# Two-layer modulated transformer: attention, gated linear attention, Fourier mixing, feed-forward

A Trainium2 kernel in Tile, and a series of changes to it. Each change is traced through the code, then its result is given.

The kernel runs two layers over 1024 latent and 256 context tokens, with each float32 operand of a `gemm` split into a high and a low float32r part so that three matmuls form one product. Generators for projection, attention and gated linear attention are interleaved by `weave`, which always resumes the stream with the smallest share of its stated total; that fixes the order in which instructions are written. Intermediate rows such as `gq`, `gk`, `q` and `mix` go through DRAM tiles, and SBUF and PSUM tiles rotate through slots per tag. Tile derives the semaphores from the written order, and the `emitted` set makes `gla` yield until the last `gq` (or, without `need`, `gk`) rows it reads have been written in code. In PSUM, `S` takes three banks for scores, `mm` two for accumulators and `t` three for transposes and small products.

## The inputs

The reference program's inputs, by name, type and shape:

~~~text
x: float32 [1, 1024, 1024]
c: float32 [1, 1024]
ctx: float32 [1, 256, 1024]
c_ctx: float32 [1024]
w_mod: float32 [2, 1024, 6144]
b_mod: float32 [2, 6144]
g_norm1: float32 [2, 1024]
w_in: float32 [2, 1024, 2080]
q_norm_g: float32 [2, 64]
k_norm_g: float32 [2, 64]
attn_sink: float32 [2, 8]
w_fourier: float32 [2, 4, 64, 64]
gla_w_gate_f: float32 [2, 16, 256]
gla_b_gate_f: float32 [2, 256]
gla_w_gate_b: float32 [2, 16, 256]
gla_b_gate_b: float32 [2, 256]
gla_norm_g: float32 [2, 64]
w_out: float32 [2, 1024, 1024]
g_norm2: float32 [2, 1024]
w_ffn_in: float32 [2, 1024, 5632]
w_ffn_out: float32 [2, 2816, 1024]
~~~

## The kernel

This version passes the check below. Parts that the changes do not touch are left out, as marked.

~~~python
from contextlib import ExitStack
import numpy as np
import concourse.bass as bass
import concourse.tile as tile
from concourse import mybir
F32 = mybir.dt.float32
F32R = mybir.dt.float32r
BF16 = mybir.dt.bfloat16
U8 = mybir.dt.uint8
ACTF = mybir.ActivationFunctionType
ALU = mybir.AluOpType
AX = mybir.AxisListType
KT = 8
NL = 1024
NC = 256
DEPTH = 2
FT = 22
FB = 2
EPS = 1e-6
NEG = -1e30
class Prog:
    def __init__(self, tc, es, args, opts):
        self.tc = tc
        self.nc = tc.nc
        self.es = es
        self.__dict__.update(args)
        self.o = opts
        self.uid = 0
    def mark(self, name):
        if "marks" in self.o:
            self.o["marks"].append((self.nc.next_id(), name))
    def pool(self, name, **kw):
        return self.es.enter_context(self.tc.tile_pool(name=name, **kw))
    def order(self, after, before):
        self.tc.add_manual_dep(
            after, before.name,
            mybir.DependencyInfo(mybir.DependencyClass.NoSync, mybir.DependencyReason.DATA), reason="order")
    def t(self, pool, shape, dt, tag, bufs=None):
        self.uid += 1
        return pool.tile(shape, dt, tag=tag, name=f"{tag}_{self.uid}", bufs=bufs)
    def weave(self, *streams):
        st = [[g, float(total), 0.0, name] for name, g, total in streams]
        while st:
            s = min(st, key=lambda z: z[2] / z[1])
            self.mark(s[3])
            try:
                d = next(s[0])
                if d == 0:
                    s[2] = max([s[2]] + [z[2] / z[1] * s[1] for z in st if z is not s]) + 1e-6
                s[2] += d
            except StopIteration:
                st.remove(s)
    def chain(self, *gens):
        for g in gens:
            yield from g
    def run(self):
        tc, nc = self.tc, self.nc
        self.cp = self.pool("const", bufs=1)
        self.dp = self.pool("scr", bufs=1, space=bass.MemoryType.DRAM)
        self.wp = self.pool("ring", bufs=2)
        self.bp = self.pool("base", bufs=2)
        self.tp = self.pool("tmp", bufs=2)
        self.ps = self.pool("ps", bufs=2, space=bass.MemoryType.PSUM)
        self.S = self.ps.tile([128, 1536], F32, tag="s", name="S", bufs=1)
        self.si = 0
        self.act_set = nc.scalar.preload_act_table_set("natural_log_exp_and_others").ins
        self.mods = {}
        self.emitted = set()
        self.dram = {}
        self.xsrc = self.xT
        self.xcsrc = self.ctxT
        self.startup()
        for l in range(DEPTH):
            self.layer(l)
    def mm_ps(self, n=512):
        return self.t(self.ps, [128, 512], F32, "mm", 2)[:, :n]
    def t_ps(self, n=512):
        return self.t(self.ps, [128, 512], F32, "t", 3)[:, :n]
    def load_w(self, src, n=1024):
        nc = self.nc
        raw = self.t(self.wp, [128, 1024], F32, "raw", 2)[:, :n]
        nc.sync.dma_start(raw, src)
        hi = self.t(self.wp, [128, 1024], F32R, "wh", 3)[:, :n]
        lo = self.t(self.wp, [128, 1024], F32R, "wl", 3)[:, :n]
        self.split(raw, hi, lo)
        return hi, lo
    def split(self, raw, hi, lo):
        self.nc.scalar.copy(hi, raw)
        self.nc.vector.tensor_tensor(lo, raw, hi.bitcast(F32), ALU.subtract)
    def mm3(self, ps, wh, wl, xh, xl, start, stop):
        mm = self.nc.tensor.matmul
        mm(ps, wh, xh, start=start, stop=False)
        mm(ps, wh, xl, start=False, stop=False)
        mm(ps, wl, xh, start=False, stop=stop)
    def gemm(self, ps, w, act):
        wh, wl = w
        for k in range(KT):
            xh, xl = act(k)
            self.mm3(ps, wh[:, k * 128:(k + 1) * 128], wl[:, k * 128:(k + 1) * 128], xh, xl, k == 0, k == KT - 1)
    def consts(self, pool):
        nc, cp = self.nc, self.cp
        self.ident = cp.tile([128, 128], F32, name="ident")
        nc.sync.dma_start(self.ident[:], self.cst[:, 0:128])
        self.onesbd = cp.tile([128, 128], F32, name="onesbd")
        nc.sync.dma_start(self.onesbd[:], self.cst[:, 896:1024])
        st = self.t(pool, [128, 512], F32, "ct", 2)
        nc.sync.dma_start(st[:], self.cst[:, 128:640])
        self.identb = cp.tile([128, 128], BF16, name="identb")
        nc.vector.tensor_copy(self.identb[:], self.ident[:])
        self.maskl = cp.tile([128, 128], BF16, name="maskl")
        nc.vector.tensor_copy(self.maskl[:], st[:, 0:128])
        self.maskr = cp.tile([128, 128], BF16, name="maskr")
        nc.vector.tensor_copy(self.maskr[:], st[:, 128:256])
        self.glam = []
        for i in range(2):
            m = cp.tile([128, 2, 128], U8, name=f"glam{i}")
            nc.vector.tensor_copy(m[:], st[:, 256 + i * 128:384 + i * 128].unsqueeze(1).to_broadcast([128, 2, 128]))
            self.glam.append(m)
        st = self.t(pool, [128, 512], F32, "ct", 2)
        nc.sync.dma_start(st[:], self.cst[:, 1024:1536])
        self.scanm = cp.tile([128, 512], BF16, name="scanm")
        nc.vector.tensor_copy(self.scanm[:], st[:])
        self.abuf = []
        for d in "fb":
            a = cp.tile([128, 256], F32, name=f"abuf{d}")
            nc.gpsimd.memset(a[:], 0.0)
            self.abuf.append(a)
        self.sfin = cp.tile([128, 4, 64], F32, name="sfin")
        self.qkg_sb = cp.tile([128, 2, 2], F32, name="qkg_sb")
        nc.sync.dma_start(self.qkg_sb[:], self.qkg)
        self.nqkg = cp.tile([128, 2, 2], F32, name="nqkg")
        nc.vector.tensor_scalar(self.nqkg[:, :, 0:1], self.qkg_sb[:, :, 0:1], -0.125, None, ALU.mult)
        nc.vector.tensor_scalar(self.nqkg[:, :, 1:2], self.qkg_sb[:, :, 1:2], -1.0, None, ALU.mult)
        self.sink_sb = cp.tile([128, 2, 8], F32, name="sink_sb")
        nc.sync.dma_start(self.sink_sb[:].rearrange("p a b -> p (a b)"), self.sink.to_broadcast([128, 16]))
        self.nsink = cp.tile([128, 2, 8], F32, name="nsink")
        nc.vector.tensor_scalar(self.nsink[:], self.sink_sb[:], -1.0, None, ALU.mult)
        self.bg_sb = cp.tile([128, 2, 4], F32, name="bg_sb")
        nc.sync.dma_start(self.bg_sb[:], self.bg)
        self.nglg = cp.tile([128, 2], F32, name="nglg")
        nc.sync.dma_start(self.nglg[:], self.glg)
        nc.vector.tensor_scalar(self.nglg[:], self.nglg[:], -1.0, None, ALU.mult)
    def layer_consts(self, l):
        nc, cp = self.nc, self.cp
# ... lines 145 to 160 left out
    def startup(self):
        nc, tc = self.nc, self.tc
        self.one1 = self.cp.tile([128, 1], F32, name="one1")
        nc.vector.memset(self.one1[:], 1.0)
        self.eps1 = self.cp.tile([128, 1], F32, name="eps1")
        nc.vector.memset(self.eps1[:], EPS)
        self.ones = self.cp.tile([128, 128], F32, name="ones")
        nc.vector.memset(self.ones[:], 1.0)
        self.bmod_sb = self.cp.tile([128, DEPTH, 48], F32, name="bmod_sb")
        self.gn_sb = self.cp.tile([128, DEPTH, 2, 8], F32, name="gn_sb")
        self.csd = {}
        with tc.tile_pool(name="pre", bufs=2, reuse_waits="tile") as pp:
            cs = {}
            for s, src in (("c", self.c_ctx), ("l", self.c)):
                cs[s] = self.csilu(pp, s, src)
            self.mark("mod")
            with tc.tile_pool(name="pre2", bufs=2, reuse_waits="tile") as p2:
                rows = []
                for j in range(16):
                    raw = self.t(p2, [128, 1024], F32, "wm", 12)
                    nc.sync.dma_start(raw[:], self.wmodT[0, j])
                    rows.append(raw)
                    self.mod_row(0, "c", j, raw, cs, pp)
                nc.sync.dma_start(self.bmod_sb[:], self.bmod)
                nc.sync.dma_start(self.gn_sb[:], self.gn)
                self.mod_fin(0, "c", 0)
                self.consts(pp)
                p0 = tc.cur_priority
                tc.cur_priority = p0 + 150
                for j in range(16):
                    self.mod_row(0, "l", j, rows[j], cs, pp)
                self.mod_fin(0, "l", 0)
                tc.cur_priority = p0 + 1200
                for j in range(16, 48):
                    raw = self.t(pp, [128, 1024], F32, "wm2", 3)
                    nc.sync.dma_start(raw[:], self.wmodT[0, j])
                    for s in "cl":
                        self.mod_row(0, s, j, raw, cs, pp)
                self.mod_fin(0, "c", 1)
                self.mod_fin(0, "l", 1)
                tc.cur_priority = p0
    def csilu(self, pool, s, src):
        nc = self.nc
        c = self.t(pool, [128, 1024], F32, "cs", 2)
        e = self.t(self.wp, [128, 1024], F32, "raw", 2)
        nc.sync.dma_start(c[:], src.to_broadcast([128, 1024]))
        nc.scalar.activation(e[:], c[:], ACTF.Abs)
        nc.scalar.activation(e[:], e[:], ACTF.Exp, scale=-1.0)
        nc.scalar.activation(e[:], e[:], ACTF.Ln, bias=self.one1[:])
        nc.vector.scalar_tensor_tensor(e[:], c[:], 0.0, e[:], ALU.min, ALU.subtract)
        nc.scalar.activation(e[:], e[:], ACTF.Exp)
        nc.vector.tensor_tensor(c[:], c[:], e[:], ALU.mult)
        self.csd[s] = self.dp.tile([1, 1024], F32, name=f"cs_{s}")
        nc.sync.dma_start(self.csd[s][:], c[0:1, :])
        return c
    def mod_row(self, l, s, j, raw, cs, pool=None):
        if (l, s) not in self.mods:
            self.mods[l, s] = self.cp.tile([128, 48], F32, name=f"mod_{l}{s}")
        junk = self.t(pool or self.tp, [128, 1024], BF16, f"junk{s}" if pool else "na", 1)
        self.nc.vector.tensor_tensor_reduce(
            out=junk[:], in0=raw[:], in1=cs[s][:], op0=ALU.mult, op1=ALU.add,
            scale=1.0, scalar=0.0, accum_out=self.mods[l, s][:, j:j + 1])
    def mod_fin(self, l, s, third):
        nc = self.nc
        m = self.mods[l, s]
        j0, j1 = (0, 16) if third == 0 else (16, 48)
        nc.vector.tensor_tensor(m[:, j0:j1], m[:, j0:j1], self.bmod_sb[:, l, j0:j1], ALU.add)
        for which, base in ((0, 0), (1, 24)):
            if (which == 0) != (third == 0):
                continue
            a = self.cp.tile([128, 8], F32, name=f"a_{l}{s}{which}")
            nc.vector.scalar_tensor_tensor(
                a[:], m[:, base + 8:base + 16], 1.0, self.gn_sb[:, l, which, :], ALU.add, ALU.mult)
            nc.vector.tensor_scalar(a[:], a[:], -1.0, None, ALU.mult)
            self.mods[l, s, which] = (a, m[:, base:base + 8], m[:, base + 16:base + 24])
    def neg_rstd(self, ps, width, y0, a):
        nc = self.nc
        i = nc.scalar.activation(y0, ps, ACTF.Ln, bias=self.eps1[:], scale=1.0 / width)
        self.order(i.ins, self.act_set)
        nc.scalar.activation(y0, y0, ACTF.Exp, scale=-0.5)
        nc.scalar.activation(a, y0, ACTF.Square, scale=float(np.sqrt(0.5 / width)))
        nc.vector.scalar_tensor_tensor(a, ps, width * EPS, a, ALU.add, ALU.mult)
        nc.vector.scalar_tensor_tensor(a, a, 1.5, y0, ALU.subtract, ALU.mult)
        return a
    def streamed(self, src, t0, n):
        def get(k):
            x = self.t(self.tp, [128, 512], F32, "nx", 3)[:, :n]
            self.nc.sync.dma_start(x, src[:, k, t0:t0 + n])
            return x
        return get
    def resident(self, x, n):
        def get(k):
            return x(k)
        return get
    def norm_stats(self, x, n, own):
        nc = self.nc
        acc = self.t(self.tp, [128, 512], F32, "nacc", 1)[:, :n]
        for k in range(KT):
            xk = x(k)
            if k == 0:
                nc.scalar.activation(acc, xk, ACTF.Square)
            else:
                sq = xk if own else self.t(self.tp, [128, 512], F32, "nx", 3)[:, :n]
                nc.scalar.activation(sq, xk, ACTF.Square)
                nc.vector.tensor_tensor(acc, acc, sq, ALU.add)
        ps = self.mm_ps(n)
        nc.tensor.matmul(ps, self.ones[:], acc, start=True, stop=True)
        a2 = self.t(self.tp, [128, 512], F32, "na", 1)[:, :n]
        return self.neg_rstd(ps, 1024.0, acc, a2)
    def norm_apply(self, x, n, nr, a, sh, out, own):
        nc = self.nc
        for k in range(KT):
            hh, hl = out(k)
            xk = x(k)
            t = xk if own else self.t(self.tp, [128, 512], F32, "nx", 3)[:, :n]
            nc.vector.scalar_tensor_tensor(t, xk, a[:, k:k + 1], nr, ALU.mult, ALU.mult)
            nc.scalar.activation(hh, t, ACTF.Identity, bias=sh[:, k:k + 1])
            nc.vector.scalar_tensor_tensor(hl, t, sh[:, k:k + 1], hh.bitcast(F32), ALU.add, ALU.subtract)
    def act_tiles(self, pool, tag, bufs, kp, n):
        hh = [self.t(pool, [128, kp, n], F32R, tag, bufs) for _ in range(KT // kp)]
        hl = [self.t(pool, [128, kp, n], F32R, tag, bufs) for _ in range(KT // kp)]
        return lambda k: (hh[k // kp][:, k % kp, :], hl[k // kp][:, k % kp, :])
    def layer(self, l):
        nc, tc = self.nc, self.tc
        need = l < DEPTH - 1
        self.layer_consts(l)
        with tc.tile_pool(name=f"mix{l}", bufs=2, reuse_waits="tile") as mp:
            self.mp = mp
            self.P0 = self.t(mp, [128, 640], F32, "P", 4)
            self.kdl = self.t(mp, [128, 2, 2, NL], F32R, "kdl", 1)
            self.kdc = self.t(mp, [128, 2, 2, NC], F32R, "kdc", 1)
            self.vgl = self.t(mp, [128, 8, 384], F32, "vgl", 1)
            self.vgc = self.t(mp, [128, 2, 384], F32, "vgc", 1)
            self.zl = self.t(mp, [96, NL], F32R, "zl", 1)
            self.zc = self.t(mp, [96, NC], F32R, "zc", 1)
            for s, n in (("l", NL), ("c", NC)):
                nb = n // 128
                for nm, shp in (("gq", [2, 128, n]), ("gk", [2, 128, n]), ("sr", [2, 128, n]), ("u", [2, 128, n]),
                                ("q", [nb, 128, 8, 128]), ("mix", [128, 8, n])):
                    self.dram[s, nm] = self.dp.tile(shp, F32, name=f"{nm}_{s}{l}")
            if l == 0:
                self.weave((f"projc{l}", self.project(l, "c", 0, NC, True), 1))
                self.weave((f"proj0_{l}", self.project(l, "l", 0, 512), 92),
                           (f"ctxmix{l}", self.chain(self.gla(l, "c", True), self.attend(l, "c", 0),
                                                     self.attend(l, "c", 1), self.fnet_ctx(l)), 45))
                self.weave((f"proj1_{l}", self.project(l, "l", 512, 512), 92),
                           (f"att{l}", self.chain(*[self.attend(l, "l", i) for i in range(3)]), 55))
                self.weave((f"att{l}", self.chain(*[self.attend(l, "l", i) for i in range(3, 8)]), 90),
                           (f"gla{l}", self.gla(l, "l", True), 60))
                self.weave((f"fft{l}", self.fnet_lat(l), 1))
                self.weave((f"cffn{l}", self.out_ffn_ctx(l), 1))
            else:
                self.weave((f"proj0_{l}", self.project(l, "l", 0, 512, act=self.next_act), 92))
                self.weave((f"projc{l}", self.project(l, "c", 0, NC, False), 1))
                self.weave((f"proj1_{l}", self.project(l, "l", 512, 512), 92),
                           (f"gla{l}", self.chain(self.gla(l, "c", False), self.gla(l, "l", True)), 70),
                           (f"att{l}", self.chain(*[self.attend(l, "l", i) for i in range(3)]), 55))
                self.weave((f"att{l}", self.chain(*[self.attend(l, "l", i) for i in range(3, 8)]), 90))
                self.weave((f"fft{l}", self.fnet_lat(l), 1))
        self.out_ffn_lat(l)
    def project(self, l, s, t0, n, full=True, act=None):
# ... lines 322 to 367 left out
        if lat:
            rope = self.t(self.bp, [128, 2, 512], F32, "XC", 2)
            nc.sync.dma_start(rope[:], self.rope[:, :, t0:t0 + n])
        else:
            rope = None
        mp = self.mp
        for nm, m, j in tiles:
            w = self.load_w(self.wfm[l, m].rearrange("p a b -> p (a b)"))
            ps = self.mm_ps(n)
            self.gemm(ps, w, act)
            yield 5.1 * n / 512
            if nm in ("q", "k"):
                self.qk(l, s, nm, j, ps, t0, n, rope)
            elif nm == "gr":
                raw = self.t(mp, [128, 512], F32, "pa", 2)[:, :n]
                e = self.t(mp, [128, 512], F32, "pb", 1)[:, :n]
                nc.scalar.copy(raw, ps)
                nc.scalar.activation(e, ps, ACTF.Abs)
                self.silu_tail(raw, e)
                nc.vector.tensor_tensor(raw, raw, e, ALU.mult)
                nc.sync.dma_start(self.dram[s, "sr"][j, :, t0:t0 + n], raw)
            else:
                raw = self.t(mp, [128, 512], F32, "pa", 2)[:, :n]
                nc.scalar.copy(raw, ps)
                nc.sync.dma_start(self.dram[s, nm][j, :, t0:t0 + n], raw)
            self.emitted.add((l, s, nm, j, t0 + n))
    def silu_tail(self, raw, e):
        nc = self.nc
        nc.scalar.activation(e, e, ACTF.Exp, scale=-1.0)
        nc.scalar.activation(e, e, ACTF.Ln, bias=self.one1[:])
        nc.vector.scalar_tensor_tensor(e, raw, 0.0, e, ALU.min, ALU.subtract)
        nc.scalar.activation(e, e, ACTF.Exp)
    def qk(self, l, s, nm, j, ps, t0, n, rope):
        nc, mp = self.nc, self.mp
        raw = self.t(mp, [128, 512], F32, "pa", 2)[:, :n]
        nc.scalar.copy(raw, ps)
        sq = self.t(mp, [128, 512], F32, "pb", 1)[:, :n]
        nc.scalar.activation(sq, ps, ACTF.Square)
        ms = self.t_ps(n)
        nc.tensor.matmul(ms, self.onesbd[:], sq, start=True, stop=True)
        a = self.t(mp, [128, 512], F32, "pc", 1)[:, :n]
        nr = self.neg_rstd(ms, 64.0, sq, a)
        g = self.nqkg[:, l, 0:1] if nm == "q" else self.nqkg[:, l, 1:2]
        nc.vector.scalar_tensor_tensor(raw, raw, g, nr, ALU.mult, ALU.mult)
        if rope is not None:
            nc.vector.stream_shuffle(sq, raw, mask=[(i + 16) % 32 for i in range(32)])
            nc.vector.tensor_tensor(a, raw, rope[:, 0, :], ALU.mult)
            nc.gpsimd.tensor_tensor(sq, sq, rope[:, 1, :], ALU.mult)
            nc.vector.tensor_tensor(raw, a, sq, ALU.add)
        hi = self.t(mp, [128, 512], F32R, "qh", 1)[:, :n]
        lo = self.t(mp, [128, 512], F32R, "ql", 1)[:, :n]
        self.split(raw, hi, lo)
        if nm == "q":
# ... lines 421 to 428 left out
        else:
            kd = self.kdl if s == "l" else self.kdc
            for kv in range(2):
                for hl_, src in ((0, hi), (1, lo)):
                    for half in range(2):
                        nc.sync.dma_start(
                            kd[half * 64:half * 64 + 64, kv, hl_, t0:t0 + n].bitcast(F32),
                            src[kv * 64:kv * 64 + 64, :].bitcast(F32))
    def attend(self, l, s, i):
        nc, mp = self.nc, self.mp
        lat = s == "l"
        if lat:
            lo, hi = max(0, i - 1), min(8, i + 2)
        else:
            lo, hi = 0, 0
# ... lines 444 to 447 left out
        for g in range(2):
            qb = self.t(mp, [128, 4, 128], F32R, "qld", 2)
            nc.sync.dma_start(qb[:].bitcast(F32), self.dram[s, "q"][i, :, g * 4:g * 4 + 4, :])
            sums = self.t(self.tp, [128, 4], F32, "sums", 2)
            nm = self.t(self.tp, [128, 4], F32, "nm", 2)
            pl = []
            for hh in range(4):
                h = g * 4 + hh
                if self.si == 0:
                    c0, l0 = 512, 512 - w
                    sall = self.S[:, l0:768]
                else:
                    c0, l0 = 768, 1024
                    sall = self.S[:, 768:1024 + w]
                off_l, off_c = l0 - min(l0, c0), c0 - min(l0, c0)
                self.si ^= 1
                sc = self.S[:, c0:c0 + 256]
                loc = self.S[:, l0:l0 + w]
                q = qb[:, hh, :]
                nc.tensor.matmul(sc, q, self.kdc[:, g, 0, :], start=True, stop=False)
                nc.tensor.matmul(sc, q, self.kdc[:, g, 1, :], start=False, stop=True)
                if lat:
                    nc.tensor.matmul(loc, q, self.kdl[:, g, 0, lo * 128:hi * 128], start=True, stop=False)
                    masks = []
                    if i > 0:
                        masks.append((0, self.maskl))
                    if i < 7:
                        masks.append((w - 128, self.maskr))
                    nc.tensor.matmul(loc, q, self.kdl[:, g, 1, lo * 128:hi * 128], start=False, stop=False)
                    for mi, (off, mk) in enumerate(masks):
                        nc.tensor.matmul(loc[:, off:off + 128], self.identb[:], mk[:], start=False,
                                         stop=mi == len(masks) - 1)
                mx = self.t(self.tp, [128, 1], F32, "mx", 3)
                nc.vector.tensor_reduce(mx[:], sall, axis=AX.X, op=ALU.max)
                nc.vector.tensor_scalar(nm[:, hh:hh + 1], mx[:], -1.0, self.nsink[:, l, h:h + 1], ALU.mult, ALU.min)
                if self.P0 is not None:
                    P, self.P0 = self.P0, None
                else:
                    P = self.t(mp, [128, 640], F32, "P", 4)
                nc.scalar.activation(P[:, :256 + w], sall, ACTF.Exp, bias=nm[:, hh:hh + 1],
                                     accum_out=sums[:, hh:hh + 1])
                pl.append((P, off_l, off_c))
                yield 0.8 if lat else 0.3
            es = self.t(self.tp, [128, 4], F32, "es", 2)
            nc.vector.tensor_tensor(es[:], nm[:], self.sink_sb[:, l, g * 4:g * 4 + 4], ALU.add)
            nc.scalar.activation(es[:], es[:], ACTF.Exp)
            nc.vector.tensor_tensor(es[:], es[:], sums[:], ALU.add)
            nc.vector.reciprocal(es[:], es[:])
            for hh in range(4):
                P = pl[hh][0]
                nc.gpsimd.tensor_scalar(P[:, :256 + w], P[:, :256 + w], es[:, hh:hh + 1], 1.0, ALU.mult, ALU.mult)
            row = []
            for kb in range(nkb):
                tp = self.t_ps()
                for hh in range(4):
                    P, off_l, off_c = pl[hh]
                    c = off_c + kb * 128 if kb < 2 else off_l + (kb - 2) * 128
                    nc.tensor.transpose(tp[:, hh * 128:(hh + 1) * 128], P[:, c:c + 128], self.ident[:])
                pt = self.t(mp, [128, 512], F32, "pt", 10)[:]
                if kb % 2:
                    nc.scalar.copy(pt, tp)
                else:
                    nc.vector.tensor_copy(pt, tp)
                row.append(pt)
                yield 0.5
            pts.append(row)
# ... lines 514 to 524 left out
    def gla(self, l, s, need):
        nc, mp = self.nc, self.mp
        lat = s == "l"
        T = NL if lat else NC
        nch = T // 64
        cw = min(512, T)
        nq = T // cw
        ncc = cw // 64
        vg = self.vgl if lat else self.vgc
        zt = self.zl if lat else self.zc
        def tmp(tag, dt=F32):
            if lat:
                return self.t(mp, [128, 512], dt, tag, 2 if tag == "pa" else 1)[:]
            return self.t(self.tp, [128, 256], dt, "c1", 3)[:]
        def group():
            if lat and l == 0:
                return [self.t(self.bp, [128, 1024], F32, "H", 8)[:] for _ in range(3)]
            if lat:
                r = []
                for _ in range(3):
                    tag = (("HC", 4), ("HC", 4), ("XC", 2), ("HC", 4), ("HC", 4), ("G2", 1))[self.gsel % 6]
                    r.append(self.t(mp if tag[0] == "G2" else self.bp, [128, 1024], F32, *tag)[:])
                    self.gsel += 1
                return r
            big = self.t(self.bp, [128, 4, 256], F32, "HC", 4)
            return [big[:, i, :] for i in range(3)]
        self.gsel = 0
        while (l, s, "gq" if need else "gk", 1, T) not in self.emitted:
            yield 0
        for j in range(2):
            heads = []
            for hh in range(2):
                h = 2 * j + hh
                qd, en, st = group()
                heads.append((qd, en, st))
                for half in range(2):
                    if need:
                        nc.sync.dma_start(qd[half * 64:half * 64 + 64, :], self.dram[s, "gq"][j, hh * 64:hh * 64 + 64, :])
                dcol = self.t(self.tp, [128, 16], F32, "dcol", 2)
                sl = lambda c, st=st: st[:, c * 64:(c + 1) * 64]
                if lat:
                    nc.vector.tensor_copy(sl(0)[0:64], self.sfin[0:64, h, :])
# ... lines 567 to 570 left out
                for c in range(nq):
                    cs = slice(c * cw, (c + 1) * cw)
                    kd = tmp("qh")
                    for half in range(2):
                        nc.sync.dma_start(kd[half * 64:half * 64 + 64, :], self.dram[s, "gk"][j, hh * 64:hh * 64 + 64, cs])
                    ps = self.t_ps(cw)
                    nc.tensor.matmul(ps, self.wg_sb[:, h, :], zt[:, cs], start=True, stop=True)
                    e = tmp("pa")
                    bb = tmp("pb")
# ... lines 580 to 606 left out
                    for par in range(2):
                        U = self.t_ps(ncc * 32)
# ... lines 609 to 612 left out
                        for d in range(2):
# ... lines 614 to 618 left out
                            b1 = ch.index(ok[0])
                            dst = st[rows, :].rearrange("p (c e) -> p c e", e=64)[:, o:o + 2 * len(ok) - 1:2, :]
                            nc.scalar.copy(dst, U[rows, b1 * 64:(b1 + len(ok)) * 64].rearrange("p (c e) -> p c e", e=64))
                            if fin and not lat:
                                bi = ch.index(fin[0])
                                nc.scalar.copy(self.sfin[rows, h, :], U[rows, bi * 64:(bi + 1) * 64])
                        yield 0.5
                for k in range(nch):
                    for d in range(2):
                        c = k if d == 0 else nch - 1 - k
                        rows = slice(d * 64, d * 64 + 64)
                        if k < nch - 1:
                            dst = sl(c + 1 - 2 * d)[rows]
                        elif lat:
                            continue
                        else:
                            dst = self.sfin[rows, h, :]
                        nc.vector.scalar_tensor_tensor(dst, sl(c)[rows], dcol[rows, c:c + 1], dst, ALU.mult, ALU.add)
                    if k % 4 == 3:
                        yield 0.1
            if not need:
                continue
            for c in range(nq):
                O = self.t_ps(cw)
                cs = slice(c * cw, (c + 1) * cw)
                for hh in range(2):
                    h = 2 * j + hh
                    qd, en, st = heads[hh]
                    tps = []
                    for d in range(2):
                        tp = self.t_ps(cw)
                        rows = slice(d * 64, d * 64 + 64)
                        for b in range(cw // 128):
                            bs = slice(c * cw + b * 128, c * cw + (b + 1) * 128)
                            nc.tensor.matmul(tp[:, b * 128:(b + 1) * 128], en[rows, bs], qd[rows, bs], start=True, stop=True)
                        tps.append(tp)
                    yield 2.0
                    at = tmp("pa")
                    for z in range(0, cw, 256):
                        for d in range(2):
                            nc.vector.copy_predicated(
                                self.abuf[d][:], self.glam[d][:].rearrange("p a b -> p (a b)"), tps[d][:, z:z + 256])
                        nc.gpsimd.tensor_tensor(at[:, z:z + 256], self.abuf[0][:], self.abuf[1][:], ALU.add)
                    orow = slice(hh * 64, hh * 64 + 64)
                    for b in range(cw // 128):
                        gb = c * (cw // 128) + b
                        nc.tensor.matmul(O[orow, b * 128:(b + 1) * 128], vg[:, gb, 128 + h * 64:192 + h * 64],
                                         at[:, b * 128:(b + 1) * 128], start=True, stop=False)
                        for z in range(2):
                            ch = 2 * gb + z
                            nc.tensor.matmul(O[orow, b * 128 + z * 64:b * 128 + z * 64 + 64],
                                             st[:, ch * 64:(ch + 1) * 64], qd[:, ch * 64:(ch + 1) * 64],
                                             start=False, stop=z == 1)
                    yield 2.0
                ob = tmp("pb")
                sq = tmp("pc")
                nc.scalar.copy(ob, O)
                nc.scalar.activation(sq, O, ACTF.Square)
                ms = self.t_ps(cw)
                nc.tensor.matmul(ms, self.onesbd[:], sq, start=True, stop=True)
                a = tmp("pa")
                nr = self.neg_rstd(ms, 64.0, sq, a)
                nc.vector.scalar_tensor_tensor(ob, ob, self.nglg[:, l:l + 1], nr, ALU.mult, ALU.mult)
                sr = tmp("pa")
                nc.sync.dma_start(sr, self.dram[s, "sr"][j, :, cs])
                nc.gpsimd.tensor_tensor(ob, ob, sr, ALU.mult)
                nc.sync.dma_start(self.dram[s, "mix"][:, 6 + j, cs], ob)
                yield 0.9
    def fnet_ctx(self, l):
        nc = self.nc
# ... lines 689 to 709 left out
    def fnet_lat(self, l):
        nc = self.nc
        for j in range(2):
# ... lines 713 to 757 left out
            nc.sync.dma_start(self.dram["l", "mix"][:, 4 + j, :], y[:])
    def load_mix(self, s, act, c0, n, pool, tag, bufs):
        for k in range(KT):
            hi, lo = act(k)
            raw = self.t(pool, [128, 512 if n == 512 else n], F32, tag, bufs)[:, :n]
            self.nc.sync.dma_start(raw, self.dram[s, "mix"][:, k, c0:c0 + n])
            self.split(raw, hi, lo)
    def out_proj(self, l, act, x, n, gt):
        nc = self.nc
        for m in range(KT):
            w = self.load_w(self.wout[l, m].rearrange("p a b -> p (a b)"))
            ps = self.mm_ps(n)
            self.gemm(ps, w, act)
            nc.vector.scalar_tensor_tensor(x(m), ps, gt[:, m:m + 1], x(m), ALU.mult, ALU.add)
    def out_ffn_ctx(self, l):
# ... lines 773 to 813 left out
        xo = self.dp.tile([128, KT, n], F32, name=f"xc_{l}")
        for q in range(2):
            nc.sync.dma_start(xo[:, q * 4:(q + 1) * 4, :], xt[q][:])
        self.xcsrc = xo
    def next_mod(self, l, pool):
        nc = self.nc
        cs = {}
# ... lines 821 to 832 left out
    def out_ffn_lat(self, l):
# ... lines 834 to 836 left out
        with tc.tile_pool(name=f"ffn{l}", bufs=2, reuse_waits="tile") as fp:
# ... lines 838 to 860 left out
            xo = self.out if last else self.dp.tile([128, KT, NL], F32, name=f"xl_{l}")
# ... lines 862 to 866 left out
                    def gate(f, ci, act, w):
                        ps = self.mm_ps()
                        self.gemm(ps, w, act)
                        sg = self.t(self.tp, [128, 512], F32, "nx", 3)
                        i = nc.scalar.activation(sg[:], ps, ACTF.Silu)
                        self.last_silu = i.ins
                        return sg
                    def up(f, ci, act, w, sg):
                        ps = self.mm_ps()
                        self.gemm(ps, w, act)
                        nc.vector.tensor_tensor(sg[:], ps, sg[:], ALU.mult)
                        if b % 2:
                            g = self.t(self.bp, [128, 2, n], F32R, "HC", 4)
                        else:
                            g = self.t(fp, [128, 2, n], F32R, "G", 4)
                        self.split(sg[:], g[:, 0, :], g[:, 1, :])
                        gs[f, ci] = g
# ... lines 884 to 922 left out
NAMES = ["xT", "ctxT", "c", "c_ctx", "wmodT", "bmod", "gn", "wfm", "wtm", "qkg", "sink", "wfbd", "wg3", "bg",
         "glg", "wout", "wff1", "wff2", "cst", "rope", "tab"]
def build(tc, *aps, opts=None):
    args = dict(zip(NAMES + ["out"], aps))
    with ExitStack() as es:
        p = Prog(tc, es, args, opts or {})
        p.run()
def shape_constants():
# ... lines 931 to 950 left out
    col = np.tile(np.arange(64, dtype=f), rows)
# ... lines 952 to 968 left out
def layout(x, c, ctx, c_ctx, w_mod, b_mod, g_norm1, w_in, q_norm_g, k_norm_g, attn_sink, w_fourier, gla_w_gate_f,
           gla_b_gate_f, gla_w_gate_b, gla_b_gate_b, gla_norm_g, w_out, g_norm2, w_ffn_in, w_ffn_out):
    A = {k: np.asarray(v) for k, v in locals().items()}
    L = DEPTH
# ... lines 973 to 1009 left out
def kernel(**inputs):
    import concourse.bacc as _bacc
    from concourse.bass_utils import run_bass_kernel_spmd as _run
    arrays = layout(**inputs)
    nc = _bacc.Bacc("TRN2", target_bir_lowering=False, num_devices=1)
    args = [nc.dram_tensor(n, a.shape, mybir.dt.from_np(a.dtype), kind="ExternalInput").ap() for n, a in arrays.items()]
    args.append(nc.dram_tensor("out0", (128, KT, NL), F32, kind="ExternalOutput").ap())
    with tile.TileContext(nc) as tc:
        build(tc, *args)
    r = _run(nc, [arrays], core_ids=[0])
    y = r.results[0]["out0"]
    return np.ascontiguousarray(y.transpose(2, 1, 0).reshape(1, NL, KT * 128))
~~~

## The check

Each version is built for the chip and then run in the instruction-level simulator with its race detector on. The run must end, and the outputs must be finite and agree with the reference within bounds. A version can fail by a data race (a PSUM bank conflict among them), a semaphore race, a deadlock, NaN or inf, wrong values, a read of memory that it has not written, or a refusal by the build. The simulator fills memory that was never written with NaN and refuses most reads of bytes that still belong to an earlier tile. Tile gives a tile its slot at its first write; tiles of one tag take their slots in the order in which the code first writes them, while other ready work may be reordered; a deadlock over slots is found when the kernel is built.

## Change 1, to the kernel above

~~~diff
--- before.py
+++ after.py
@@ -61,8 +61,6 @@
         self.bp = self.pool("base", bufs=2)
         self.tp = self.pool("tmp", bufs=2)
         self.ps = self.pool("ps", bufs=2, space=bass.MemoryType.PSUM)
-        self.S = self.ps.tile([128, 1536], F32, tag="s", name="S", bufs=1)
-        self.si = 0
         self.act_set = nc.scalar.preload_act_table_set("natural_log_exp_and_others").ins
         self.mods = {}
         self.emitted = set()
@@ -75,7 +73,7 @@
     def mm_ps(self, n=512):
         return self.t(self.ps, [128, 512], F32, "mm", 2)[:, :n]
     def t_ps(self, n=512):
-        return self.t(self.ps, [128, 512], F32, "t", 3)[:, :n]
+        return self.t(self.ps, [128, 512], F32, "t", 2)[:, :n]
     def load_w(self, src, n=1024):
         nc = self.nc
         raw = self.t(self.wp, [128, 1024], F32, "raw", 2)[:, :n]
@@ -252,6 +250,10 @@
         def get(k):
             return x(k)
         return get
+    def ntmp(self, n):
+        if n == 512:
+            return self.t(self.tp, [128, 512], F32, "nx", 3)[:]
+        return self.t(self.tp, [128, 256], F32, "c1", 3)[:, :n]
     def norm_stats(self, x, n, own):
         nc = self.nc
         acc = self.t(self.tp, [128, 512], F32, "nacc", 1)[:, :n]
@@ -260,7 +262,7 @@
             if k == 0:
                 nc.scalar.activation(acc, xk, ACTF.Square)
             else:
-                sq = xk if own else self.t(self.tp, [128, 512], F32, "nx", 3)[:, :n]
+                sq = xk if own else self.ntmp(n)
                 nc.scalar.activation(sq, xk, ACTF.Square)
                 nc.vector.tensor_tensor(acc, acc, sq, ALU.add)
         ps = self.mm_ps(n)
@@ -272,7 +274,7 @@
         for k in range(KT):
             hh, hl = out(k)
             xk = x(k)
-            t = xk if own else self.t(self.tp, [128, 512], F32, "nx", 3)[:, :n]
+            t = xk if own else self.ntmp(n)
             nc.vector.scalar_tensor_tensor(t, xk, a[:, k:k + 1], nr, ALU.mult, ALU.mult)
             nc.scalar.activation(hh, t, ACTF.Identity, bias=sh[:, k:k + 1])
             nc.vector.scalar_tensor_tensor(hl, t, sh[:, k:k + 1], hh.bitcast(F32), ALU.add, ALU.subtract)
@@ -453,16 +455,11 @@
             pl = []
             for hh in range(4):
                 h = g * 4 + hh
-                if self.si == 0:
-                    c0, l0 = 512, 512 - w
-                    sall = self.S[:, l0:768]
-                else:
-                    c0, l0 = 768, 1024
-                    sall = self.S[:, 768:1024 + w]
-                off_l, off_c = l0 - min(l0, c0), c0 - min(l0, c0)
-                self.si ^= 1
-                sc = self.S[:, c0:c0 + 256]
-                loc = self.S[:, l0:l0 + w]
+                st = self.t(self.ps, [128, 1024], F32, "s", 2)
+                sall = st[:, 512 - w:768]
+                off_l, off_c = 0, w
+                sc = st[:, 512:768]
+                loc = st[:, 512 - w:512]
                 q = qb[:, hh, :]
                 nc.tensor.matmul(sc, q, self.kdc[:, g, 0, :], start=True, stop=False)
                 nc.tensor.matmul(sc, q, self.kdc[:, g, 1, :], start=False, stop=True)
@@ -483,7 +480,7 @@
                 if self.P0 is not None:
                     P, self.P0 = self.P0, None
                 else:
-                    P = self.t(mp, [128, 640], F32, "P", 4)
+                    P = self.t(self.bp, [128, 1024], F32, "H", 8) if (l==1 and i>=3) else self.t(mp, [128, 640], F32, "P", 4)
                 nc.scalar.activation(P[:, :256 + w], sall, ACTF.Exp, bias=nm[:, hh:hh + 1],
                                      accum_out=sums[:, hh:hh + 1])
                 pl.append((P, off_l, off_c))
@@ -639,10 +636,9 @@
             if not need:
                 continue
             for c in range(nq):
-                O = self.t_ps(cw)
                 cs = slice(c * cw, (c + 1) * cw)
+                ats = []
                 for hh in range(2):
-                    h = 2 * j + hh
                     qd, en, st = heads[hh]
                     tps = []
                     for d in range(2):
@@ -659,6 +655,12 @@
                             nc.vector.copy_predicated(
                                 self.abuf[d][:], self.glam[d][:].rearrange("p a b -> p (a b)"), tps[d][:, z:z + 256])
                         nc.gpsimd.tensor_tensor(at[:, z:z + 256], self.abuf[0][:], self.abuf[1][:], ALU.add)
+                    ats.append(at)
+                O = self.t_ps(cw)
+                for hh in range(2):
+                    h = 2 * j + hh
+                    qd, en, st = heads[hh]
+                    at = ats[hh]
                     orow = slice(hh * 64, hh * 64 + 64)
                     for b in range(cw // 128):
                         gb = c * (cw // 128) + b
~~~

The change replaces the fixed score tile `S` with a two-slot `s` tag, cuts `t` from three slots to two, takes some temporaries from `c1` and some `P` tiles from `H`, and gathers both `at` tiles in `gla` before writing `O`. Two things are to be checked: whether two `t` slots suffice for `tps` and `O` in `gla`, and whether `pa` can supply both held `at` tiles beside `project`'s `raw`.

`ats` moves `O = self.t_ps(cw)` behind both heads. `gla` writes two `tps`, frees them through `copy_predicated`, writes the next two, and only then `O`; the `ms` that follows needs a second slot. In this loop the stream alone never holds more than two `t` tiles, so its own count fits.

The `at` of `hh` 0 keeps one of two `pa` slots until the matmuls into `O`, which now stand after the `at` of `hh` 1. `gla` stops at `yield 2.0` with the `tps` of `hh` 1 in both `t` slots. In layer 1 `weave` emits at one such pause a transpose of `attend`, which queues for `t`, and a step of `project`: `qk` writes `raw` into the second `pa` slot, and its `ms` queues for `t` too.

The add into the second `at` now needs `pa`. One holder waits for `O`, the other for `ms`, and both of those need `t`. The `t` holders still have their reads at `z` 256, which overwrite `abuf` and so wait for the add at `z` 0. That add has no slot: the circle is closed.

Verdict: it deadlocks.

Result: the version deadlocked.

~~~text
DeadlockException: Deadlock detected!
Tile XC_3285_17307 (needed by I-17311, InstTensorCopy from kernel.py::563) is waiting for a slot of tag 'XC' of pool 'base' (bufs=2); all of that tag's slots are held by XC_3024_15962, XC_3111_16378.
Tile G2_3310_17463 (needed by I-17467, InstTensorCopy from kernel.py::563) is waiting for a slot of tag 'G2' of pool 'mix1' (bufs=1); all of that tag's slots are held by G2_3135_16521.
Tile s_3362_17766 (needed by I-17767, InstMatmult from kernel.py::464) is waiting for a slot of tag 's' of pool 'ps' (bufs=2); all of that tag's slots are held by s_3356_17742, s_3359_17754.
[cut]
~~~

## Change 2, to the kernel above

~~~diff
--- before.py
+++ after.py
@@ -65,7 +65,6 @@
         self.si = 0
         self.act_set = nc.scalar.preload_act_table_set("natural_log_exp_and_others").ins
         self.mods = {}
-        self.emitted = set()
         self.dram = {}
         self.xsrc = self.xT
         self.xcsrc = self.ctxT
@@ -390,7 +389,6 @@
                 raw = self.t(mp, [128, 512], F32, "pa", 2)[:, :n]
                 nc.scalar.copy(raw, ps)
                 nc.sync.dma_start(self.dram[s, nm][j, :, t0:t0 + n], raw)
-            self.emitted.add((l, s, nm, j, t0 + n))
     def silu_tail(self, raw, e):
         nc = self.nc
         nc.scalar.activation(e, e, ACTF.Exp, scale=-1.0)
@@ -549,8 +547,6 @@
             big = self.t(self.bp, [128, 4, 256], F32, "HC", 4)
             return [big[:, i, :] for i in range(3)]
         self.gsel = 0
-        while (l, s, "gq" if need else "gk", 1, T) not in self.emitted:
-            yield 0
         for j in range(2):
             heads = []
             for hh in range(2):
~~~

The change removes the `emitted` set and the loop in which `gla` yields zero until `project` has emitted its last `gq` or `gk` tile. Two things are to be checked: whether every `gla` read of the `gq`, `gk` and `sr` DRAM tiles is emitted after the `project` write of those columns, and whether `zl` and `vgl` are fully written before the `gla` matmuls that read them.

In layer 0 the weave that holds `gla(l, "l", True)` starts after the weaves of both `project` halves have ended, so those reads follow their writes. In layer 1 `proj1_1` and the two `gla` passes share one weave. The printed yields of the context pass are 1.1 per head, 4.4 of 70 for four heads, about 6%. `project` charges 5.1 of 92 for each `gemm` and writes a tile only when resumed, so at 6% it is near the start of its tiles.

The latent pass then begins at once with the DMA into `qd` from `self.dram[s, "gq"][j, hh * 64:hh * 64 + 64, :]`, all 1024 columns. Columns 512 to 1023 belong to `proj1_1`, whose `gq` write is emitted later. Tile orders by emission, so that write waits for this read, and half of each row is memory never written: NaN.

The writes of `zl` and `vgl` are in lines left out; the matmuls that read them are emitted after this DMA, and the fault in `gq` alone decides the result.

Verdict: it produces NaN or inf.

Result: the version produced NaN or inf.

~~~text
NonfiniteError: gq_l1_14186 has 32768 nan elements, 50%
~~~

## Change 3, to the kernel above

~~~diff
--- before.py
+++ after.py
@@ -44,10 +44,7 @@
             s = min(st, key=lambda z: z[2] / z[1])
             self.mark(s[3])
             try:
-                d = next(s[0])
-                if d == 0:
-                    s[2] = max([s[2]] + [z[2] / z[1] * s[1] for z in st if z is not s]) + 1e-6
-                s[2] += d
+                s[2] += next(s[0])
             except StopIteration:
                 st.remove(s)
     def chain(self, *gens):
@@ -65,7 +62,6 @@
         self.si = 0
         self.act_set = nc.scalar.preload_act_table_set("natural_log_exp_and_others").ins
         self.mods = {}
-        self.emitted = set()
         self.dram = {}
         self.xsrc = self.xT
         self.xcsrc = self.ctxT
@@ -97,13 +93,13 @@
         for k in range(KT):
             xh, xl = act(k)
             self.mm3(ps, wh[:, k * 128:(k + 1) * 128], wl[:, k * 128:(k + 1) * 128], xh, xl, k == 0, k == KT - 1)
-    def consts(self, pool):
+    def consts(self):
         nc, cp = self.nc, self.cp
         self.ident = cp.tile([128, 128], F32, name="ident")
         nc.sync.dma_start(self.ident[:], self.cst[:, 0:128])
         self.onesbd = cp.tile([128, 128], F32, name="onesbd")
         nc.sync.dma_start(self.onesbd[:], self.cst[:, 896:1024])
-        st = self.t(pool, [128, 512], F32, "ct", 2)
+        st = self.t(self.tp, [128, 512], F32, "nx", 3)
         nc.sync.dma_start(st[:], self.cst[:, 128:640])
         self.identb = cp.tile([128, 128], BF16, name="identb")
         nc.vector.tensor_copy(self.identb[:], self.ident[:])
@@ -116,7 +112,7 @@
             m = cp.tile([128, 2, 128], U8, name=f"glam{i}")
             nc.vector.tensor_copy(m[:], st[:, 256 + i * 128:384 + i * 128].unsqueeze(1).to_broadcast([128, 2, 128]))
             self.glam.append(m)
-        st = self.t(pool, [128, 512], F32, "ct", 2)
+        st = self.t(self.tp, [128, 512], F32, "nx", 3)
         nc.sync.dma_start(st[:], self.cst[:, 1024:1536])
         self.scanm = cp.tile([128, 512], BF16, name="scanm")
         nc.vector.tensor_copy(self.scanm[:], st[:])
@@ -180,22 +176,22 @@
                     raw = self.t(p2, [128, 1024], F32, "wm", 12)
                     nc.sync.dma_start(raw[:], self.wmodT[0, j])
                     rows.append(raw)
-                    self.mod_row(0, "c", j, raw, cs, pp)
+                    self.mod_row(0, "c", j, raw, cs)
                 nc.sync.dma_start(self.bmod_sb[:], self.bmod)
                 nc.sync.dma_start(self.gn_sb[:], self.gn)
                 self.mod_fin(0, "c", 0)
-                self.consts(pp)
                 p0 = tc.cur_priority
                 tc.cur_priority = p0 + 150
                 for j in range(16):
-                    self.mod_row(0, "l", j, rows[j], cs, pp)
+                    self.mod_row(0, "l", j, rows[j], cs)
                 self.mod_fin(0, "l", 0)
+                self.consts()
                 tc.cur_priority = p0 + 1200
                 for j in range(16, 48):
                     raw = self.t(pp, [128, 1024], F32, "wm2", 3)
                     nc.sync.dma_start(raw[:], self.wmodT[0, j])
                     for s in "cl":
-                        self.mod_row(0, s, j, raw, cs, pp)
+                        self.mod_row(0, s, j, raw, cs)
                 self.mod_fin(0, "c", 1)
                 self.mod_fin(0, "l", 1)
                 tc.cur_priority = p0
@@ -213,10 +209,10 @@
         self.csd[s] = self.dp.tile([1, 1024], F32, name=f"cs_{s}")
         nc.sync.dma_start(self.csd[s][:], c[0:1, :])
         return c
-    def mod_row(self, l, s, j, raw, cs, pool=None):
+    def mod_row(self, l, s, j, raw, cs):
         if (l, s) not in self.mods:
             self.mods[l, s] = self.cp.tile([128, 48], F32, name=f"mod_{l}{s}")
-        junk = self.t(pool or self.tp, [128, 1024], BF16, f"junk{s}" if pool else "na", 1)
+        junk = self.t(self.tp, [128, 1024], BF16, "na", 1)
         self.nc.vector.tensor_tensor_reduce(
             out=junk[:], in0=raw[:], in1=cs[s][:], op0=ALU.mult, op1=ALU.add,
             scale=1.0, scalar=0.0, accum_out=self.mods[l, s][:, j:j + 1])
@@ -390,7 +386,6 @@
                 raw = self.t(mp, [128, 512], F32, "pa", 2)[:, :n]
                 nc.scalar.copy(raw, ps)
                 nc.sync.dma_start(self.dram[s, nm][j, :, t0:t0 + n], raw)
-            self.emitted.add((l, s, nm, j, t0 + n))
     def silu_tail(self, raw, e):
         nc = self.nc
         nc.scalar.activation(e, e, ACTF.Exp, scale=-1.0)
@@ -549,8 +544,6 @@
             big = self.t(self.bp, [128, 4, 256], F32, "HC", 4)
             return [big[:, i, :] for i in range(3)]
         self.gsel = 0
-        while (l, s, "gq" if need else "gk", 1, T) not in self.emitted:
-            yield 0
         for j in range(2):
             heads = []
             for hh in range(2):
~~~

The change drops the `emitted` gate and the zero-yield branch of `weave`, moves `consts` after `mod_fin(0, "l", 0)` with staging in `nx`, and puts `junk` in the one-slot `na` tag. Two things are to be checked: whether `weave` emits `project`'s `gq`, `gk` and `sr` writes before the `gla` reads of them, and whether `na` can serve the `mod_row` and `norm_stats` tiles in code order without a cycle.

The loop on `emitted` held the only printed `yield 0`, so dropping that branch of `weave` alters nothing by itself. Without the loop, however, layer 1's latent `gla` shares a weave with `proj1_1` and reads `gq` over all 1024 columns, with no line placing the writes of columns 512 to 1023 ahead of it. That is a fault, but one that only a run can meet; slots are settled earlier, when the kernel is built.

All junk tiles now share `na`, with one slot, and are first written in code order: sixteen for "c", then sixteen for "l". The sixteen rows of `wm` have twelve slots. Each row is read twice, by `mod_row(0, "c", ...)` and later by `mod_row(0, "l", ...)`, so it is released only after its "l" read.

Rows 0 to 11 fill `wm`. Row 12 waits for row 0, whose remaining reader is the "l" step 0. That step writes junk in `na`, behind the "c" step 12. The "c" step 12 reads row 12, which has no slot. The circle is closed, before any `norm_stats` tile reaches `na`.

Verdict: it deadlocks.

Result: the version deadlocked.

~~~text
DeadlockException: Deadlock detected!
Tile wm_29_159 (needed by I-160, InstDMACopy from kernel.py::177) is waiting for a slot of tag 'wm' of pool 'pre2' (bufs=12); all of that tag's slots are held by wm_11_123, wm_13_127, wm_15_131, wm_17_135, wm_19_139, wm_21_143, wm_23_147, wm_25_151, wm_27_155, wm_5_110, wm_7_115, wm_9_119.
Tile wh_198_638 (needed by I-640, InstTensorCopy from kernel.py::84) is waiting for a slot of tag 'wh' of pool 'ring' (bufs=3); all of that tag's slots are held by wh_189_584, wh_192_602, wh_195_620.
Tile raw_213_724 (needed by I-725, InstDMACopy from kernel.py::78) is waiting for a slot of tag 'raw' of pool 'ring' (bufs=2); all of that tag's slots are held by raw_197_636, raw_203_668.
[cut]
~~~

## Change 4, to the kernel above

~~~diff
--- before.py
+++ after.py
@@ -61,7 +61,7 @@
         self.bp = self.pool("base", bufs=2)
         self.tp = self.pool("tmp", bufs=2)
         self.ps = self.pool("ps", bufs=2, space=bass.MemoryType.PSUM)
-        self.S = self.ps.tile([128, 1536], F32, tag="s", name="S", bufs=1)
+        self.S = self.ps.tile([128, 2048], F32, tag="s", name="S", bufs=1)
         self.si = 0
         self.act_set = nc.scalar.preload_act_table_set("natural_log_exp_and_others").ins
         self.mods = {}
@@ -73,9 +73,9 @@
         for l in range(DEPTH):
             self.layer(l)
     def mm_ps(self, n=512):
-        return self.t(self.ps, [128, 512], F32, "mm", 2)[:, :n]
+        return self.t(self.ps, [128, 512], F32, "mm", 4)[:, :n]
     def t_ps(self, n=512):
-        return self.t(self.ps, [128, 512], F32, "t", 3)[:, :n]
+        return self.t(self.ps, [128, 512], F32, "mm", 4)[:, :n]
     def load_w(self, src, n=1024):
         nc = self.nc
         raw = self.t(self.wp, [128, 1024], F32, "raw", 2)[:, :n]
@@ -252,6 +252,10 @@
         def get(k):
             return x(k)
         return get
+    def ntmp(self, n):
+        if n == 512:
+            return self.t(self.tp, [128, 512], F32, "nx", 3)[:]
+        return self.t(self.tp, [128, 256], F32, "c1", 3)[:, :n]
     def norm_stats(self, x, n, own):
         nc = self.nc
         acc = self.t(self.tp, [128, 512], F32, "nacc", 1)[:, :n]
@@ -260,7 +264,7 @@
             if k == 0:
                 nc.scalar.activation(acc, xk, ACTF.Square)
             else:
-                sq = xk if own else self.t(self.tp, [128, 512], F32, "nx", 3)[:, :n]
+                sq = xk if own else self.ntmp(n)
                 nc.scalar.activation(sq, xk, ACTF.Square)
                 nc.vector.tensor_tensor(acc, acc, sq, ALU.add)
         ps = self.mm_ps(n)
@@ -272,7 +276,7 @@
         for k in range(KT):
             hh, hl = out(k)
             xk = x(k)
-            t = xk if own else self.t(self.tp, [128, 512], F32, "nx", 3)[:, :n]
+            t = xk if own else self.ntmp(n)
             nc.vector.scalar_tensor_tensor(t, xk, a[:, k:k + 1], nr, ALU.mult, ALU.mult)
             nc.scalar.activation(hh, t, ACTF.Identity, bias=sh[:, k:k + 1])
             nc.vector.scalar_tensor_tensor(hl, t, sh[:, k:k + 1], hh.bitcast(F32), ALU.add, ALU.subtract)
@@ -453,13 +457,10 @@
             pl = []
             for hh in range(4):
                 h = g * 4 + hh
-                if self.si == 0:
-                    c0, l0 = 512, 512 - w
-                    sall = self.S[:, l0:768]
-                else:
-                    c0, l0 = 768, 1024
-                    sall = self.S[:, 768:1024 + w]
-                off_l, off_c = l0 - min(l0, c0), c0 - min(l0, c0)
+                c0 = 512 + 1024 * self.si
+                l0 = c0 - w
+                sall = self.S[:, l0:c0 + 256]
+                off_l, off_c = 0, w
                 self.si ^= 1
                 sc = self.S[:, c0:c0 + 256]
                 loc = self.S[:, l0:l0 + w]
@@ -483,7 +484,7 @@
                 if self.P0 is not None:
                     P, self.P0 = self.P0, None
                 else:
-                    P = self.t(mp, [128, 640], F32, "P", 4)
+                    P = self.t(self.bp, [128, 1024], F32, "H", 8) if (l==1 and i>=3) else self.t(mp, [128, 640], F32, "P", 4)
                 nc.scalar.activation(P[:, :256 + w], sall, ACTF.Exp, bias=nm[:, hh:hh + 1],
                                      accum_out=sums[:, hh:hh + 1])
                 pl.append((P, off_l, off_c))
~~~

The change widens `S` to four banks with one two-bank half per head, merges `mm` and `t` into one four-slot `mm` tag, and takes some temporaries from `c1` and some `P` tiles from `H`. Two things are to be checked: whether four shared slots cover `O`, `tps` and the `gemm` accumulators in first-write order, and whether earlier `H` tiles are released when layer 1's `attend` writes `P` there.

`S` takes four banks and `mm` the other four. `O` gets its slot at its first matmul, after the first head's `at`, so `gla` holds two `tps` in `hh` 0 and, with `O`, three tiles in `hh` 1. Across a yield `project` holds one accumulator; `qk` reads `ps` for the last time before it writes `ms`. That makes four. An `attend` transpose emitted then waits for the `tps`, which need only a `pa` slot for `at`. The earlier `at` was spent in matmuls already emitted. One `project` step (5.1 of 92) outweighs the pause (2.0 of 70), so at most one `raw` stands ahead. `at` takes the second `pa` slot and the `tps` are freed.

`P` goes to `H` only for `l==1 and i>=3`, in a weave that `attend` has alone. `weave` returns when `st` is empty, so every `H` read of the earlier streams is already emitted and depends on nothing later; `group` uses `H` only in layer 0. Each `g` writes four `P`, last read by its own transposes, so eight slots hold two groups.

Verdict: it passes the check.

Result: the version passed the check.

## Change 5, on top of change 4

~~~diff
--- before.py
+++ after.py
@@ -457,10 +457,13 @@
             pl = []
             for hh in range(4):
                 h = g * 4 + hh
-                c0 = 512 + 1024 * self.si
-                l0 = c0 - w
-                sall = self.S[:, l0:c0 + 256]
-                off_l, off_c = 0, w
+                if self.si == 0:
+                    c0, l0 = 512, 512 - w
+                    sall = self.S[:, l0:768]
+                else:
+                    c0, l0 = 768, 1024
+                    sall = self.S[:, 768:1024 + w]
+                off_l, off_c = l0 - min(l0, c0), c0 - min(l0, c0)
                 self.si ^= 1
                 sc = self.S[:, c0:c0 + 256]
                 loc = self.S[:, l0:l0 + w]
~~~

The change restores the packed score layout, in which the two `sc` regions are adjacent in one bank of `S`, while `S` stays 2048 wide and the merged `mm` tag keeps four slots. Two things are to be checked: whether a `start=True` matmul into one `sc` leaves the other head's scores intact, and whether the four `mm` slots cover `O`, `tps` and the `gemm` accumulators in first-write order.

The two `sc` regions are columns 512 to 767 and 768 to 1023 of `S`, one 2 KiB bank; the two `loc` regions lie in the banks on either side. Each `sc` gets two matmuls, `start=True` and then `stop=True`, before the next head's are written. Tile orders accesses of one bank within a tile, so no other start falls between them, nor a write during a read. The Trainium skill, page "PSUM — Partial Sum Buffer", states that a starting matmul clears the bank's written bits and leaves the data. The other head's sum is complete by then and is only read by `tensor_reduce` and `Exp`, so it is intact.

For `mm`, the output loop of `gla` holds at most `O` and two `tps`, and `project` one accumulator across a yield: four. A transpose of `attend` may then wait for the `tps`. Their release needs `at` in `pa`, which has two slots. The previous `at` is spent in earlier matmuls, and a pause of 2.0/70 admits at most one `project` step of 5.1/92, hence one `raw`. `at` gets the other slot, and the queue moves.

Verdict: it passes the check.

Result: the version passed the check.

## Change 6, on top of change 5

~~~diff
--- before.py
+++ after.py
@@ -61,7 +61,7 @@
         self.bp = self.pool("base", bufs=2)
         self.tp = self.pool("tmp", bufs=2)
         self.ps = self.pool("ps", bufs=2, space=bass.MemoryType.PSUM)
-        self.S = self.ps.tile([128, 2048], F32, tag="s", name="S", bufs=1)
+        self.S = self.ps.tile([128, 1536], F32, tag="s", name="S", bufs=1)
         self.si = 0
         self.act_set = nc.scalar.preload_act_table_set("natural_log_exp_and_others").ins
         self.mods = {}
@@ -73,9 +73,9 @@
         for l in range(DEPTH):
             self.layer(l)
     def mm_ps(self, n=512):
-        return self.t(self.ps, [128, 512], F32, "mm", 4)[:, :n]
+        return self.t(self.ps, [128, 512], F32, "mm", 2)[:, :n]
     def t_ps(self, n=512):
-        return self.t(self.ps, [128, 512], F32, "mm", 4)[:, :n]
+        return self.t(self.ps, [128, 512], F32, "t", 3)[:, :n]
     def load_w(self, src, n=1024):
         nc = self.nc
         raw = self.t(self.wp, [128, 1024], F32, "raw", 2)[:, :n]
@@ -487,7 +487,7 @@
                 if self.P0 is not None:
                     P, self.P0 = self.P0, None
                 else:
-                    P = self.t(self.bp, [128, 1024], F32, "H", 8) if (l==1 and i>=3) else self.t(mp, [128, 640], F32, "P", 4)
+                    P = self.t(mp, [128, 640], F32, "P", 4)
                 nc.scalar.activation(P[:, :256 + w], sall, ACTF.Exp, bias=nm[:, hh:hh + 1],
                                      accum_out=sums[:, hh:hh + 1])
                 pl.append((P, off_l, off_c))
~~~

The change returns `S` to 1536 columns, splits the PSUM tag into two `mm` and three `t` slots, and takes every later `P` from the four-slot tag in `mp`, keeping `ntmp`. Two things are to be checked: whether three `t` slots cover `O` and both `tps` beside the woven streams' `t` tiles, and whether the three `c1` slots serve both the norm temporaries and the context `gla`.

`S`, `mm` and `t` take three, two and three banks, all eight. In `hh` 1 the latent `gla` holds `O` and both `tps`, every `t` slot, while it stands at `yield 2.0`. A transpose of `attend` or the `ms` of `qk` emitted there has to wait. What frees the `tps` is the add into `at`, which needs a `pa` slot. The matmuls that read the `at` of `hh` 0 are emitted before these `tps`. During a pause of 2.0/70, 2.9%, `weave` lets `project` write at most one `raw`, since the `gemm` before the next one adds 5.1/92, 5.5%. So one `raw` can hold one `pa` slot and `at` has the other. The copies run, the `tps` go, and the waiting tiles are served.

In `norm_stats` and `norm_apply` a `c1` tile is written and last read within one `k`, so one is live. `out_ffn_ctx`, whose norms take the `c1` temporaries, has a weave of its own, which is emitted after the context `gla` has ended. At the tail of that `gla`, `ob`, `sq` and `a` are live together, exactly three, and `sr` is first written after `a` is read. Three slots serve both.

Verdict: it passes the check.

Result: the version passed the check.

## Change 7, on top of change 5

~~~diff
--- before.py
+++ after.py
@@ -61,7 +61,7 @@
         self.bp = self.pool("base", bufs=2)
         self.tp = self.pool("tmp", bufs=2)
         self.ps = self.pool("ps", bufs=2, space=bass.MemoryType.PSUM)
-        self.S = self.ps.tile([128, 2048], F32, tag="s", name="S", bufs=1)
+        self.S = self.ps.tile([128, 1536], F32, tag="s", name="S", bufs=1)
         self.si = 0
         self.act_set = nc.scalar.preload_act_table_set("natural_log_exp_and_others").ins
         self.mods = {}
@@ -73,9 +73,9 @@
         for l in range(DEPTH):
             self.layer(l)
     def mm_ps(self, n=512):
-        return self.t(self.ps, [128, 512], F32, "mm", 4)[:, :n]
+        return self.t(self.ps, [128, 512], F32, "mm", 2)[:, :n]
     def t_ps(self, n=512):
-        return self.t(self.ps, [128, 512], F32, "mm", 4)[:, :n]
+        return self.t(self.ps, [128, 512], F32, "t", 3)[:, :n]
     def load_w(self, src, n=1024):
         nc = self.nc
         raw = self.t(self.wp, [128, 1024], F32, "raw", 2)[:, :n]
@@ -264,7 +264,7 @@
             if k == 0:
                 nc.scalar.activation(acc, xk, ACTF.Square)
             else:
-                sq = xk if own else self.ntmp(n)
+                sq = xk if own else self.t(self.tp, [128, 512], F32, "nx", 3)[:, :n]
                 nc.scalar.activation(sq, xk, ACTF.Square)
                 nc.vector.tensor_tensor(acc, acc, sq, ALU.add)
         ps = self.mm_ps(n)
~~~

The change returns `S` to 1536 columns, splits the PSUM tag into two `mm` and three `t` slots, and takes `sq` in `norm_stats` from `nx`, while `norm_apply` keeps `ntmp` and some `P` tiles stay in `H`. Two things are to be checked: whether three `nx` slots serve both the streamed `xk` and `sq`, and whether three `t` slots cover `O` and `tps` beside the woven streams.

In `norm_stats` a streamed `xk` is one `nx` tile, filled by DMA, and `sq` is that same tile; with a resident `x` only `sq` is an `nx` tile. The add into `acc` is the last read of `sq`, so at most one is live in any `k`. Neither `norm_stats` nor `norm_apply` yields, so no other stream's `nx` tile is written inside either. The other slots only let the next tile be written early, and each wait is for a read already written in code. In `norm_apply` the temporary for the resident context is in `c1`, and at 512 columns one of three is again live.

`t` has three banks beside two for `mm` and three for `S`. With `O` and the second head's `tps` the latent `gla` fills them at `yield 2.0`, and a transpose or `qk`'s `ms` waits. The `tps` depend on `at`, which wants `pa`. The first head's `at` is read by matmuls emitted earlier, and the pause, 2.0/70, fits at most one `project` step of 5.1/92, hence one `raw`. The second `pa` slot goes to `at`, the copies finish, and `t` is freed.

Verdict: it passes the check.

Result: the version passed the check.

## Change 8, on top of change 5

~~~diff
--- before.py
+++ after.py
@@ -61,7 +61,7 @@
         self.bp = self.pool("base", bufs=2)
         self.tp = self.pool("tmp", bufs=2)
         self.ps = self.pool("ps", bufs=2, space=bass.MemoryType.PSUM)
-        self.S = self.ps.tile([128, 2048], F32, tag="s", name="S", bufs=1)
+        self.S = self.ps.tile([128, 1536], F32, tag="s", name="S", bufs=1)
         self.si = 0
         self.act_set = nc.scalar.preload_act_table_set("natural_log_exp_and_others").ins
         self.mods = {}
@@ -73,9 +73,9 @@
         for l in range(DEPTH):
             self.layer(l)
     def mm_ps(self, n=512):
-        return self.t(self.ps, [128, 512], F32, "mm", 4)[:, :n]
+        return self.t(self.ps, [128, 512], F32, "mm", 2)[:, :n]
     def t_ps(self, n=512):
-        return self.t(self.ps, [128, 512], F32, "mm", 4)[:, :n]
+        return self.t(self.ps, [128, 512], F32, "t", 3)[:, :n]
     def load_w(self, src, n=1024):
         nc = self.nc
         raw = self.t(self.wp, [128, 1024], F32, "raw", 2)[:, :n]
@@ -276,7 +276,7 @@
         for k in range(KT):
             hh, hl = out(k)
             xk = x(k)
-            t = xk if own else self.ntmp(n)
+            t = xk if own else self.t(self.tp, [128, 512], F32, "nx", 3)[:, :n]
             nc.vector.scalar_tensor_tensor(t, xk, a[:, k:k + 1], nr, ALU.mult, ALU.mult)
             nc.scalar.activation(hh, t, ACTF.Identity, bias=sh[:, k:k + 1])
             nc.vector.scalar_tensor_tensor(hl, t, sh[:, k:k + 1], hh.bitcast(F32), ALU.add, ALU.subtract)
~~~

The change returns `S` to 1536 columns, splits the PSUM tag into two `mm` and three `t` slots, and takes `t` in `norm_apply` from `nx`, while `norm_stats` keeps `ntmp`. Two things are to be checked: whether layer 1's `P` tiles in `H` get slots whose earlier tenants have been fully read, and whether three `nx` slots serve both the streamed `xk` and `t` in `norm_apply`.

`P` is taken from `H` only where `l==1 and i>=3`. Those five `attend` calls form a weave of their own, written after the one with `proj1_1` and `gla`, and `weave` returns only when `st` is empty. The reads of earlier `H` tiles in those streams are thus already emitted, and none depends on a later `P`. In `group`, `H` serves layer 0 alone. Tile releases a slot after all accessors of its tile, so no tenant is overwritten. Four `P` per `g` are last read by that group's transposes, and eight slots hold two groups.

In `norm_apply` a streamed `xk` is one `nx` tile and `t` is that same tile; with a resident `x` only `t` is an `nx` tile. The activation into `hh` and the subtraction into `hl` are the last reads of `t`. One of three slots is live, and the others take the next tile early. `norm_stats` keeps `sq` in `c1` for the resident context, and at 512 columns uses one of the three. Neither function yields, so no foreign `nx` tile comes between. The PSUM tags sum to 3 + 2 + 3, eight banks, with the same slots as in the kernel above.

Verdict: it passes the check.

Result: the version passed the check.
